# A change to a kernel

A Trainium2 kernel in raw Bass. Each change is traced through the code before it is run; then its result is given, and at the end why.

## The inputs

From the reference program:

~~~python
D_MODEL = 1024
BATCH = 1
SEQ = 256
DEPTH = 1
GRID_W = 64
CTX_LEN = 256
N_BRANCH = 3
BRANCH_WIDTH = D_MODEL // 2
POOL_WINDOWS = (2, 4, 8, 16)
POOL_GROUPS = len(POOL_WINDOWS)
POOL_GROUP_DIM = BRANCH_WIDTH // POOL_GROUPS
DIFF_HEAD_DIM = 64
DIFF_HEADS = BRANCH_WIDTH // (2 * DIFF_HEAD_DIM)
DIFF_V_DIM = 2 * DIFF_HEAD_DIM
DIFF_QK_WIDTH = DIFF_HEADS * 2 * DIFF_HEAD_DIM
DIFF_V_WIDTH = DIFF_HEADS * DIFF_V_DIM
ROPE_AXIS_FREQS = DIFF_HEAD_DIM // 4
ROPE_THETA = 10000.0
Q_BLOCK = 128
RWKV_HEAD = 64
RWKV_HEADS = BRANCH_WIDTH // RWKV_HEAD
RWKV_WIDTH = RWKV_HEADS * RWKV_HEAD
DECAY_LORA = 64
AAA_LORA = 64
GATE_LORA = 128
RWKV_SPLITS = (RWKV_WIDTH, RWKV_WIDTH, RWKV_WIDTH, 2 * DECAY_LORA, 2 * AAA_LORA, GATE_LORA)
RWKV_IN = 3 * RWKV_WIDTH + 2 * DECAY_LORA + 2 * AAA_LORA + GATE_LORA
IN_SPLITS = (BRANCH_WIDTH, DIFF_QK_WIDTH, DIFF_QK_WIDTH, DIFF_V_WIDTH, RWKV_IN, N_BRANCH * D_MODEL)
N_GROUPS = 4
EXPERTS_PER_GROUP = 8
TOP_K = 2
N_MOD = 6
def setup_inputs(seed=0):
    out = dict(first_inputs(seed))
    for name, value in second_inputs(seed + 1).items():
        if name != "x":
            out[name + "_2"] = value
    return out
def setup_inputs(seed=0):
    import zlib
    import numpy as np
    out = dict(_drawn_inputs(seed))
    spreads = {}
    factors = {'norm1_g': 2.801,
     'pool_scale': 2.903,
     'q_norm_g': 6.383,
     'k_norm_g': 5.819,
     'lambda_qk': 8.0,
     'subln_g': 4.424,
     'decay_w2': 4.473,
     'aaa_a2': 3.102,
     'k_k': 3.183,
     'gn_w': 6.814,
     'gn_b': 7.977,
     'mla_q_norm_2': 8.0,
     'mla_kv_norm_2': 8.0,
     'na_rel_bias_2': 28.394,
     'swa_sinks_2': 56.404}
    for name, (base, spread) in spreads.items():
        noise = np.random.default_rng([zlib.crc32(name.encode()), seed]).standard_normal(out[name].shape)
        drawn = base * np.exp(spread * noise) if base else spread * noise
        out[name] = jnp.asarray(drawn.astype(out[name].dtype))
    for name, factor in factors.items():
        out[name] = (out[name] * factor).astype(out[name].dtype)
    return out
~~~

## The kernel

This version passes the check below. Parts that the changes do not touch are left out, as marked.

~~~python
import math
from contextlib import ExitStack
import numpy as np
import concourse.bass as bass
from concourse import mybir
F32 = mybir.dt.float32
U32 = mybir.dt.uint32
I32 = mybir.dt.int32
ALU = mybir.AluOpType
ACT = mybir.ActivationFunctionType
AX = mybir.AxisListType.X
P = 128
D = 1024
KD = D // P
SEQ = 256
CTX = 256
T = CTX + SEQ
LAT = slice(CTX, T)
# ... lines 19 to 23 left out
CH = 64
NCH = T // CH
NE, NG, EPG = 32, 4, 8
SLOTS = 64
# ... lines 28 to 35 left out
TILE = 2048
UPT = TILE // P
RING = 6
# ... lines 39 to 59 left out
def constants():
    eye = np.eye(P, dtype=np.float32)
    i, j = np.arange(P)[:, None], np.arange(P)[None, :]
    c = {}
    c["ident"] = eye
    c["ones"] = np.ones((P, P), np.float32)
    c["blk"] = (i // 64 == j // 64).astype(np.float32)
    c["cos64"], c["sin64"], c["perm64"] = _rope(32, 64)
    c["cos32"], c["sin32"], c["perm32"] = _rope(16, 32)
# ... lines 69 to 81 stand in the diff
    q, k = np.arange(SEQ)[:, None], np.arange(SEQ)[None, :]
    far = np.where(np.abs(q - k) <= 128, 0.0, NEG).astype(np.float32)
    c["swa"] = np.concatenate([far[:P], far[P:]], 1)
    c["number"] = np.arange(P, dtype=np.float32)[:, None]
    cnt = []
    for w in POOL_WINDOWS:
        lo = np.clip(np.arange(SEQ) - w // 2, 0, SEQ - 1)
        hi = np.clip(np.arange(SEQ) + w // 2 - 1, 0, SEQ - 1)
# ... lines 90 to 92 left out
def offsets(widths):
    out, at = {}, 0
# ... lines 95 to 99 left out
CONST_WIDTHS = [(n, v.shape[1]) for n, v in constants().items() if n not in LATE]
CONST_AT, CONST_W = offsets(CONST_WIDTHS)
# ... lines 102 to 110 left out
SW_W = max(SW1_W, SW2_W)
# ... lines 112 to 127 left out
class Side:
    def __init__(self, nc, eng, name, full, back, chain, reads, named):
        self.nc, self.eng, self.name = nc, eng, name
        self.full, self.back, self.chain = full, back, chain
        self.reads, self.named = reads, named
        self.n_back = self.n_chain = self.n_read = 0
        self.own = {}
        self.base, self.it, self.step = {}, None, {}
    def at(self, key, value):
        if self.it is None or key not in self.step:
            return value
        return value + self.it * self.step[key]
    def take(self):
        bank, n = self.reads[self.n_read]
        self.n_read += 1
        self.eng.wait_ge(self.full, self.at("full", n))
        return bank
    def gives(self, ins):
        ins.then_inc(self.back, 1)
        self.n_back += 1
        self.eng.wait_ge(self.back, self.at("back_" + self.name, self.n_back))
    def given(self, ins):
        ins.then_inc(self.back, 1)
        self.n_back += 1
    def does(self, ins):
        ins.then_inc(self.chain, 1)
        self.n_chain += 1
        self.eng.wait_ge(self.chain, self.at("chain_" + self.name, self.n_chain))
    def signals(self, ins, name):
        sem = self.named(name)
        ins.then_inc(sem, 1)
        self.own[name] = self.own.get(name, 0) + 1
        self.eng.wait_ge(sem, self.at(name, self.own[name]))
def build(nc, dram, out):
    with ExitStack() as ctx:
        def sb(name, cols, dt=F32):
            return ctx.enter_context(nc.sbuf_tensor(name, [P, cols], dt))
        sems = {}
        def S(name):
            if name not in sems:
                sems[name] = ctx.enter_context(nc.semaphore(name))
            return sems[name]
        ring = sb("ring", RING * TILE)
# ... lines 171 to 173 left out
        con = sb("con", CONST_W)
        sw = sb("sw", SW_W)
# ... lines 176 to 187 left out
        MX, LM, GNC = 148, 80, 96
        neglam = small[:, LM + 4:LM + 5]
# ... lines 190 to 196 stand in the diff
            o, w = CONST_AT[name]
            return con[:, o:o + w]
# ... lines 199 to 201 left out
        def region(base, cols, pattern=None, **kw):
            v = arena[:, base:base + cols]
            return v.rearrange(pattern, **kw) if pattern else v
        slots_x = [ring[:, i * TILE:(i + 1) * TILE] if i < RING else region(EXTRA + (i - RING) * TILE, TILE)
                   for i in range(BODY)]
        id2 = C("eye64")
# ... lines 208 to 210 left out
        full, chain = S("product_complete"), {n: S(f"{n}_step") for n in ("act", "dve")}
        back = {n: S(f"{n}_gave_back") for n in ("act", "dve")}
        ring_full = [S(f"weights_in_{i}") for i in range(RING)]
        full_x, back_x = S("expert_product_complete"), {n: S(f"{n}_gave_back_expert") for n in ("act", "dve")}
        ring_x = [S(f"expert_weights_in_{i}") for i in range(BODY)]
        ORDER = ("act", "dve", "dve", "dve", "dve", "dve", "act", "act", "act", "dve", "dve", "act")
# ... lines 217 to 222 left out
        reads = {"act": [], "dve": []}
        tile_free = []
# ... lines 225 to 239 left out
        LW = region(0, 4096, "p (x t) -> p x t", x=8)
        AG = region(4096, 4096, "p (x t) -> p x t", x=8)
        ARL = region(8192, 4096, "p (x c n) -> p x c n", x=8, c=4)
        ARC = region(12288, 2048, "p (x c n) -> p x c n", x=8, c=4)
        u_r = region(14336, 1024, "p (j t) -> p j t", j=4)
        u_k = region(15360, 2048, "p (j t) -> p j t", j=4)
        u_v = region(17408, 2048, "p (j t) -> p j t", j=4)
        u_w, u_a, u_g = region(19456, 512), region(19968, 512), region(20480, 256)
        KK = region(20736, 2048, "p (j t) -> p j t", j=4)
        TMP = 22784
# ... lines 250 to 267 stand in the diff
        ysq = region(9216, 1024, "p (x n) -> p x n", x=16)
        sig = region(0, 6 * 256, "p (x t) -> p x t", x=6)
# ... lines 270 to 315 left out
        dstd = region(ATT + 5120, 1024, "p (h t) -> p h t", h=4)
        RKs = region(19456, 1024, "p (j t) -> p j t", j=4)
# ... lines 318 to 326 stand in the diff
            return dict(p=at(1024 * (u % 3)), t=at(3072 + 1024 * (u % 2)),
                        nm=small[:, MX + 8 * (u % 4):MX + 8 * (u % 4) + 2],
# ... lines 329 to 331 left out
        def pair(u, base, qk, nk, pv, to, bias=None, sink=None, comb=False, need=()):
            return dict(work(u, base), qk=qk, nk=nk, pv=pv, out=to, bias=bias, sink=sink, comb=comb, need=need)
        HALF = (slice(0, 64), slice(64, 128))
# ... lines 335 to 370 left out
        def barrier(side, name, k):
            me = side if isinstance(side, str) else side.name
            eng = {"pe": nc.tensor, "act": nc.scalar, "dve": nc.vector}[me]
            if me != "pe":
                if side.n_back:
                    eng.wait_ge(side.back, side.n_back)
# ... lines 377 to 379 left out
            for other in ("pe", "act", "dve"):
                if other != me:
# ... lines 382 to 390 stand in the diff
                    return v
# ... lines 392 to 401 stand in the diff
                b, reader = j
# ... lines 403 to 410 stand in the diff
                        pe.wait_ge(st["back"][w], at("back_" + w, gave[w]))
            def unit(n=1):
                u = st["unit"]
                t, o = divmod(u, UPT)
                assert o + n <= UPT
                if o == 0:
                    pe.wait_ge(st["ring"][t % len(st["ring"])], at("tile", 16 * (t // len(st["ring"]) + 1)))
# ... lines 418 to 424 left out
            def mm(o, l, r, start, stop, **kw):
                return nc.tensor.matmul(o, l, r, start=start, stop=stop, **kw)
            def phase(k):
                if st["n"]:
                    pe.wait_ge(full, st["n"])
# ... lines 430 to 436 left out
            def modulation(x, of, cond, flush=True):
# ... lines 438 to 449 left out
                if k < KD - 1:
                    last.then_inc(full, 1)
# ... lines 452 to 489 left out
            def attention(name, pairs):
                n = len(pairs)
                turned = {}
                scored[name] = []
                for u in range(n + 3):
                    if u < n:
                        it = pairs[u]
                        for sem, count in it["need"]:
                            pe.wait_ge(S(sem), count)
# ... lines 499 to 589 left out
            for x in range(8):
# ... lines 591 to 600 left out
                src = q_in[:, x, :] if x < 4 else k_in[:, x - 4, LAT]
# ... lines 602 to 642 left out
            def quad(o, l, r, start=True, stop=True):
                for hh in range(2):
                    h = slice(64 * hh, 64 * hh + 64)
                    last = mm(o[h], l[h], r[h], start, stop)
# ... lines 647 to 774 stand in the diff
            for half in range(2):
                j = job("dve")
                b = banks[j[0]][:, :].rearrange("p (j c n) -> p j c n", j=2, c=4)
                for j2 in range(2):
                    for c in range(4):
                        last = quad(b[:, j2, c, :], ysum[:, c, 2 * half + j2, :], id2)
# ... lines 781 to 825 left out
            pe.wait_ge(S("counted"), 1)
# ... lines 827 to 864 left out
            marks["gathered"] = dict(gave)
            drained()
            n_rounds = rounds(pe)
            outer = (dict(st), dict(gave))
# ... lines 869 to 875 stand in the diff
                    j = job(reader)
                    for t in range(tiles):
                        ws = [[unit(4) for _ in range(4)] for x in range(2)]
                        for k in range(4):
                            for x in range(2):
                                c = (4 * t + k) * PAIR + SLOTS * x
                                last = mm(banks[j[0]][SLOTS * x:SLOTS * (x + 1), :], src[:, c:c + SLOTS], ws[x][k],
                                          t + k == 0, 4 * t + k == 4 * tiles - 1)
                        if t < tiles - 1:
                            last.then_inc(st["full"], 1)
# ... lines 886 to 890 left out
                pe.wait_ge(st["back"]["dve"], at("back_dve", marks["expert"]["dve"]))
                scatter(0)
                two_experts("dve", hte, 2)
                product = gave["dve"]
                scatter(1)
                pe.wait_ge(st["back"]["dve"], at("back_dve", product))
# ... lines 897 to 900 left out
                turned = gave["act"]
                pe.wait_ge(S("selected"), it + 2)
                gather(0)
                pe.wait_ge(st["back"]["act"], at("back_act", turned))
# ... lines 905 to 910 left out
                gather(1)
            assert st["n"] == 2 * PER["n"] and len(free_x) == BODY
# ... lines 913 to 919 stand in the diff
            scatter(1)
            drained("dve")
# ... lines 922 to 963 left out
            for who in up:
                pe.wait_ge(back[who], up[who])
# ... lines 966 to 992 left out
            for x in range(9):
                src = okk[:, LAT] if x == 8 else oq[:, x, :]
# ... lines 995 to 1015 left out
        def _(act):
# ... lines 1017 to 1020 left out
            act.dma_start(con[:, 0:2 * P], dram["con"][:, 0:2 * P]).then_inc(S("params_in"), 16)
            act.dma_start(arena[:, ATT:ATT + 4096], dram["xin"]).then_inc(S("x_in"), 16)
            act.dma_start(con[:, 2 * P:CONST_W], dram["con"][:, 2 * P:CONST_W]).then_inc(S("tables_in"), 16)
            act.wait_ge(S("params_in"), 32)
            def norm(name, sq, cols, after=None, lead=0):
                n = cols.stop - cols.start
                for k in range(KD):
                    if after:
                        act.wait_ge(back["dve"], marks[after]["dve"] + k + 1)
# ... lines 1030 to 1032 left out
            def modulate(name, cols, shift):
                for k in range(KD):
                    if name != "n1":
                        act.wait_ge(S("scaled_" + name), k + 1)
                    for x in ((0, 1) if cols.start == 0 else (0,)):
# ... lines 1038 to 1040 left out
                        ins = f(A[:, k, seg], A[:, k, seg], ACT.Identity, bias=bias, scale=sc)
# ... lines 1042 to 1079 left out
            act.wait_ge(back["act"], a.n_back)
            norm("n1", sq_t, slice(0, T))
            act.dma_start(sw[:, 0:SW1_W], dram["sw1"]).then_inc(S("small_in"), 16)
# ... lines 1083 to 1093 left out
            for x in range(8):
                n = SEQ if x < 4 else T
                src = q_in[:, x, :] if x < 4 else k_in[:, x - 4, :]
                if x >= 2:
                    act.wait_ge(S("qk_normed"), x - 1)
                act.wait_ge(back["act"], a.n_back)
# ... lines 1100 to 1130 left out
            for x in range(8):
                act.wait_ge(S("cumulated"), x + 1)
                f(dch[:, x, :], tots[:, x, :], ACT.Exp, scale=LOG_DECAY)
                f(e1, cumt, ACT.Exp, scale=LOG_DECAY)
                f(e2, e4, ACT.Exp, scale=LOG_DECAY)
                a.signals(f(e3, cumt, ACT.Exp, scale=-LOG_DECAY), "exps")
                if x in (2, 5, 7):
# ... lines 1138 to 1162 stand in the diff
            barrier(a, "", 3)
            for i in range(3 * KD):
# ... lines 1165 to 1167 left out
                a.given(f(sig[:, i % 6, :], b[:, 0:SEQ], ACT.Sigmoid))
            norm("n2", sq_m, LAT, after="res_n2")
# ... lines 1170 to 1204 left out
            act.dma_start(sw[:, 0:SW2_W], dram["sw2"]).then_inc(S("small_in"), 16)
            act.dma_start(arena[:, 20480:22528], dram["xin2"]).then_inc(S("x2_in"), 16)
            copies(KD, lambda k: H[:, k, 0:CTX])
            act.wait_ge(back["act"], a.n_back)
# ... lines 1209 to 1215 left out
            for x in range(3):
                src = pq[:, x, :] if x < 2 else ckv
# ... lines 1218 to 1236 left out
            def ffn(n, name):
                for g in range(FT):
                    if g >= 2:
                        act.wait_ge(back["dve"], marks[name]["dve"] + g - 1)
# ... lines 1241 to 1260 left out
            act.wait_ge(back["act"], a.n_back)
# ... lines 1262 to 1264 left out
        def _(dve):
# ... lines 1266 to 1268 left out
            ADD, SUB, MUL, MAX, EQ = ALU.add, ALU.subtract, ALU.mult, ALU.max, ALU.is_equal
# ... lines 1270 to 1390 left out
            def unit_keys(jt):
                dve.wait_ge(back["act"], marks["keys_rooted"][jt])
# ... lines 1393 to 1396 left out
            def shift(m):
                b = v.take()
                if m < 4:
                    dst, src = u_r[:, m, :], b[:, 0:SEQ]
                elif m == RW_G:
                    dst, src = u_g, b[:, LAT]
                else:
                    dst = (u_k[:, m - 4, :] if m < 8 else u_v[:, m - 8, :] if m < 12 else u_w if m == RW_W else u_a)
                    src = b[:, :]
# ... lines 1406 to 1412 left out
            for x in range(8):
                n = SEQ if x < 4 else T
                src = q_in[:, x, :] if x < 4 else k_in[:, x - 4, :]
                lat = q_in[:, x, :] if x < 4 else k_in[:, x - 4, LAT]
                r = rs2[:, x % 2, 0:n]
                dve.wait_ge(back["act"], marks["qk_rooted"][x])
# ... lines 1419 to 1435 left out
            for h in range(4):
                dve.wait_ge(back["act"], marks["diffnorm"]["act"] + h + 1)
# ... lines 1438 to 1444 left out
            dve.wait_ge(back["act"], marks["lora"]["act"] + 16)
# ... lines 1446 to 1452 left out
            for x in range(8):
# ... lines 1454 to 1458 left out
                if d == 0:
                    ins = tt(e4, cumt, lw, SUB)
                else:
                    v.does(tt(l3, tots[:, x, :].unsqueeze(2).broadcast_to((P, NCH, CH)), c3, SUB))
                    ins = tt(cumt, e4, lw, ADD)
# ... lines 1464 to 1482 left out
            def modulate_later():
                x = next(later)
                if x <= ADA:
                    modulation(x, mod2a, Q("mod_b0", 0, 96))
                else:
                    modulation(x - ADA, mod2b, Q("mod_b1", 0, 96))
            for step in range(NCH):
# ... lines 1490 to 1533 stand in the diff
            b16 = lambda z: z.unsqueeze(2).broadcast_to((P, 16, 64))
            v.does(V.tensor_reduce(mean, y16, AX, ADD))
# ... lines 1536 to 1542 left out
            for half in range(2):
                b = v.take()[:, :].rearrange("p (j t) -> p j t", j=2)
                for x in range(2):
                    jt = 2 * half + x
                    ins = ts(rwo[:, jt, :], b[:, x, :], Q("gn_w", jt), Q("gn_b", jt), MUL, ADD)
# ... lines 1548 to 1554 left out
            for m in range(KD):
                for n in range(3):
                    i = 3 * m + n
                    b = v.take()
                    dve.wait_ge(back["act"], marks["merge"]["act"] + i + 1)
                    s_ = sig[:, i % 6, :]
                    v.gives(tt(s_, s_, b[:, 0:SEQ], MUL))
                    if n == 0:
                        ins = V.tensor_copy(merged[:, m, :], s_)
                    else:
                        ins = tt(merged[:, m, :], merged[:, m, :], s_, ADD)
                    v.signals(ins, "branch_mixed")
            def residual(m, part, cols, x=None):
# ... lines 1568 to 1580 left out
                dve.wait_ge(back["dve"], v.n_back)
# ... lines 1582 to 1587 left out
            for i in range(2):
# ... lines 1589 to 1614 left out
                o1, o2 = r8[:, 112:144], r8[:, 144:176]
# ... lines 1616 to 1828 left out
    two = lambda a, b: np.stack([col(a), col(b)], 2).reshape(P, -1)
# ... lines 1830 to 1860 left out
    con = constants()
# ... lines 1862 to 1876 left out
~~~

## The check

Each version is built for the chip and then run in the instruction-level simulator with its race detector on. The run must end, and the outputs must be finite and agree with the reference within bounds. A version can fail by a data race, a semaphore race, a deadlock, NaN or inf, wrong values, a read of memory that it has not written, or a refusal by the build. The simulator fills memory that was never written with NaN and refuses most reads of bytes that still belong to an earlier tile.

## Change 1, to the kernel above

~~~diff
--- before.py
+++ after.py
@@ -69,13 +69,13 @@
     c["restart"] = np.tile((np.arange(T) % CH != 0).astype(np.float32), (P, 1))
     a, b = (np.arange(P) % 64)[:, None], np.arange(64)[None, :]
     bd = (a // 32 == b // 32)
-    for d in range(2):
-        before = a < b if d == 0 else a > b
-        upto = a <= b if d == 0 else a >= b
-        after = a > b if d == 0 else a < b
-        c[f"mB{d}"] = np.concatenate([before & bd, upto], 1).astype(np.float32)
-        c[f"mK{d}"] = np.concatenate([before, upto], 1).astype(np.float32)
-        c[f"mA{d}"] = np.concatenate([after & bd, after & ~bd], 1).astype(np.float32)
+    order = [(a < b, a <= b, a > b), (a > b, a >= b, a < b)]
+    for d, (early, upto, late) in enumerate(order):
+        c[f"mB{d}"] = np.concatenate([early & bd, upto], 1).astype(np.float32)
+    for d, (early, upto, late) in enumerate(order):
+        c[f"mK{d}"] = np.concatenate([early, upto], 1).astype(np.float32)
+    for d, (early, upto, late) in enumerate(order):
+        c[f"mA{d}"] = np.concatenate([late & bd, late & ~bd], 1).astype(np.float32)
     c["eye64"] = (a == b).astype(np.float32)
     c["tri"] = (i < j).astype(np.float32)
     c["iota"] = np.tile(np.arange(SLOTS, dtype=np.float32), (P, 1))
@@ -190,7 +190,9 @@
         c0t = small[:, 128:143]
         oneka = small[:, 144:148]
         negsink = small[:, 64:80]
-        banks = [ctx.enter_context(nc.psum_tensor(f"bank{i}", [P, 512], F32)) for i in range(8)]
+        psum = ctx.enter_context(nc.psum_tensor("bank", [P, 8 * 512], F32))
+        banks = [psum[:, 512 * i:512 * (i + 1)] for i in range(8)]
+        twin = [psum[:, 1024 * i:1024 * (i + 1)].rearrange("p (d n) -> p d n", d=2) for i in range(3)]
         H = Ht[:, :].rearrange("p (k t) -> p k t", k=KD)
         A = At[:, :].rearrange("p (k t) -> p k t", k=KD)
         def C(name):
@@ -250,18 +252,19 @@
         cumt, e1, e2, e3, e4 = (region(TMP + 512 * i, 512) for i in range(5))
         dch = small[:, 0:64].rearrange("p (x c) -> p x c", x=8)
         g_out = A[:, 0:4, 0:CTX]
-        SC = {}
-        for d, spans in enumerate((((15360, 2048), (19456, 1280)), ((20736, 2048), (22784, 2560)))):
-            o, o2 = spans[0][0], spans[1][0]
-            SC[d] = dict(
-                BM=region(o, 512, "p (j n) -> p j n", j=4), KM=region(o + 512, 512, "p (j n) -> p j n", j=4),
-                MA=region(o + 1024, 512, "p (j n) -> p j n", j=4),
-                Ad=region(o + 1536, 256, "p (j n) -> p j n", j=4), Ao=region(o + 1792, 256, "p (j n) -> p j n", j=4),
-                bt=region(o2, 256, "p (j n) -> p j n", j=4), kt=region(o2 + 256, 256, "p (j n) -> p j n", j=4),
-                vt=region(o2 + 512, 256, "p (j n) -> p j n", j=4), Pt=region(o2 + 768, 256, "p (j n) -> p j n", j=4),
-                X=region(o2 + 1024, 256, "p (j n) -> p j n", j=4))
-            SC[d]["Uu"] = SC[d]["MA"][:, :, 0:64]
-            SC[d]["state"] = sw[:, 1024 + 256 * d:1280 + 256 * d].rearrange("p (j n) -> p j n", j=4)
+        def of_jt(base, n):
+            return region(base, 8 * n, "p (d j n) -> p d j n", d=2, j=4)
+        SC = 19456
+        BM, KM, MA = of_jt(SC, 128), of_jt(SC + 1024, 128), of_jt(SC + 2048, 128)
+        Ad, Ao = of_jt(SC + 3072, 64), of_jt(SC + 3584, 64)
+        bt, kt, vt = (of_jt(SC + 4096 + 512 * i, 64) for i in range(3))
+        bkv = region(SC + 4096, 1536, "p (w d m) -> p d w m", w=3, d=2)
+        Pt, X = of_jt(15360, 64), of_jt(15872, 64)
+        Uu = MA[:, :, :, 0:64]
+        state = sw[:, 1024:1536].rearrange("p (d j n) -> p d j n", d=2, j=4)
+        def both(name):
+            o, w = CONST_AT[name + "0"]
+            return con[:, o:o + 2 * w].rearrange("p (d n) -> p d n", d=2)
         ysum = sw[:, 0:1024].rearrange("p (c j n) -> p c j n", c=4, j=4)
         rk_t = u_r
         rwo = region(8192, 1024, "p (j t) -> p j t", j=4)
@@ -318,9 +321,6 @@
         bon = region(10240, 256)
         rtmp = region(ATT2, 256)
         cnt_c, swa_c = region(16640, 1024), region(5120, 512)
-        def ktvt(d):
-            o = 19456 if d == 0 else 22784
-            return region(o + 256, 512)
         marks = {}
         def work(u, base):
             at = lambda o: [region(base + o + 512 * i, 512) for i in range(2)]
@@ -382,9 +382,9 @@
                     eng.wait_ge(S(f"{other}_at_phase"), k)
         @block.tensor
         def _(pe):
-            st = {"n": 0, "rr": 0, "unit": 0, "loop": None, "banks": 8, "full": full, "back": back, "ring": ring_full, "free": tile_free}
+            st = {"n": 0, "rr": 0, "unit": 0, "loop": None, "banks": 8, "twin": 0, "single": None, "full": full, "back": back, "ring": ring_full, "free": tile_free}
             gave = {"act": 0, "dve": 0}
-            last_user = [None] * 8
+            last_user = [[] for _ in range(8)]
             tpos = {"base": 0}
             def at(key, v):
                 if st["loop"] is None:
@@ -392,10 +392,9 @@
                 it, step = st["loop"]
                 return v + it * step[key]
             def job(reader, own=False):
-                b = 7 if own else st["rr"] % st["banks"]
+                b = 7 if own else st["rr"] % st["banks"] if st["single"] is None else st["single"]
                 st["rr"] += not own
-                if last_user[b] is not None:
-                    who, n = last_user[b]
+                for who, n in last_user[b]:
                     pe.wait_ge(st["back"][who], at("back_" + who, n))
                 return b, reader
             def done(j, last):
@@ -403,8 +402,23 @@
                 last.then_inc(st["full"], 1)
                 st["n"] += 1
                 gave[reader] += 1
-                last_user[b] = (reader, gave[reader])
+                last_user[b] = [(reader, gave[reader])]
                 reads[reader].append((banks[b], st["n"]))
+            def twin_job(*readers):
+                i = st["twin"] % 3
+                st["twin"] += 1
+                for who, n in last_user[2 * i]:
+                    pe.wait_ge(back[who], n)
+                return i, readers
+            def twin_done(j, last):
+                i, readers = j
+                last.then_inc(full, 1)
+                st["n"] += 1
+                for who in readers:
+                    gave[who] += 1
+                    reads[who].append((twin[i], st["n"]))
+                last_user[2 * i] = last_user[2 * i + 1] = [(who, gave[who]) for who in readers]
+                return dict(gave)
             def drained(*who):
                 for w in who or ("act", "dve"):
                     if gave[w]:
@@ -647,128 +661,136 @@
                 return last
             later = iter(range(ADA, 2 * ADA + 1))
             modulate_later = lambda: modulation(next(later), 2 * ADA, cond2)
+            def four(o, l, r, flip=True, start=True, stop=True):
+                for d in range(2):
+                    for hh in range(2):
+                        to = hh ^ 1 if d and flip else hh
+                        last = mm(o[d][HALF[to]], l[d][HALF[hh]], r[d][HALF[hh]], start, stop)
+                return last
+            def ready(counts, *who):
+                for w in who:
+                    pe.wait_ge(back[w], counts[w])
+            GROUPS = ((0, 1), (2, 3))
+            st["single"] = 6
+            for b in range(6):
+                for who, n in last_user[b]:
+                    pe.wait_ge(back[who], n)
+                last_user[b] = []
+            of = lambda z, *at: [z[(slice(None), d) + at] for d in range(2)]
+            eyes = [id2, id2]
             for step in range(NCH):
                 lat = step >= NCH // 2
                 cs = [step, (3 - step) if not lat else (NCH - 1 - (step - 4))]
                 two = 128 if lat else 64
-                def ar(d, jt, c):
-                    x = 4 * d + jt
-                    return ARL[:, x, c - 4, :] if lat else ARC[:, x, c, :]
-                tk = lambda c: slice(c * CH, (c + 1) * CH)
-                ready = {}
-                marks["step", step] = dict(gave)
-                for d in range(2):
-                    c = cs[d]
-                    for src in (AG, LW):
-                        j = job("dve")
-                        b = banks[j[0]][:, :].rearrange("p (j n) -> p j n", j=4)
-                        for jt in range(4):
-                            last = quad(b[:, jt, 0:two], src[:, 4 * d + jt, tk(c)], ar(d, jt, c))
-                        done(j, last)
-                    j = job("dve")
-                    b = banks[j[0]][:, :].rearrange("p (x j n) -> p x j n", x=2, j=4)
-                    for jt in range(4):
-                        quad(b[:, 0, jt, :], ar(d, jt, c)[:, 0:64], AG[:, 4 * d + jt, tk(c)])
-                        last = quad(b[:, 1, jt, :], AG[:, 4 * d + jt, tk(c)], id2)
-                    done(j, last)
-                    j = job("act")
-                    b = banks[j[0]][:, :].rearrange("p (x j n) -> p x j n", x=2, j=4)
-                    for jt in range(4):
-                        quad(b[:, 0, jt, :], LW[:, 4 * d + jt, tk(c)], id2)
-                        last = quad(b[:, 1, jt, :], u_v[:, jt, tk(c)], id2)
-                    done(j, last)
-                    ready[d] = dict(gave)
+                tk = [slice(c * CH, (c + 1) * CH) for c in cs]
+                of_x = lambda z, jt: [z[:, 4 * d + jt, tk[d]] for d in range(2)]
+                def ar(jt, lo, hi):
+                    return [(ARL[:, 4 * d + jt, cs[d] - 4, lo:hi] if lat else ARC[:, 4 * d + jt, cs[d], lo:hi])
+                            for d in range(2)]
+                made = {}
+                for g, jts in enumerate(GROUPS):
+                    j = twin_job("dve")
+                    b = twin[j[0]]
+                    for i, jt in enumerate(jts):
+                        four(of(b, slice(i * P, i * P + two)), of_x(AG, jt), ar(jt, 0, two))
+                        last = four(of(b, slice(256 + i * P, 256 + i * P + two)), of_x(LW, jt), ar(jt, 0, two))
+                    twin_done(j, last)
+                    j = twin_job("dve", "act")
+                    b = twin[j[0]]
+                    for i, jt in enumerate(jts):
+                        part = lambda w: of(b, slice(w * P + i * 64, w * P + i * 64 + 64))
+                        four(part(0), ar(jt, 0, 64), of_x(AG, jt))
+                        four(part(1), of_x(AG, jt), eyes)
+                        four(part(2), of_x(LW, jt), eyes)
+                        last = four(part(3), [u_v[:, jt, tk[d]] for d in range(2)], eyes)
+                    made[g] = twin_done(j, last)
+                    marks["turned", step, g] = made[g]["dve"]
                 for level in range(5):
-                    for d in range(2):
-                        w = SC[d]
-                        for who in ready[d]:
-                            pe.wait_ge(back[who], ready[d][who])
+                    for g, jts in enumerate(GROUPS):
+                        if level == 0:
+                            pe.wait_ge(S("masked"), 2 * step + g + 1)
+                        else:
+                            ready(made[g], "act", "dve")
+                        if level == 1:
+                            pe.wait_ge(S("begun"), 2 * step + g + 1)
                         if level > 0:
-                            j = job("dve")
-                            b = banks[j[0]][:, 0:256].rearrange("p (j n) -> p j n", j=4)
-                            for jt in range(4):
-                                last = quad(b[:, jt, :], w["MA"][:, jt, 64:128], w["Pt"][:, jt, :])
-                            done(j, last)
+                            j = twin_job("dve")
+                            b = twin[j[0]]
+                            for i, jt in enumerate(jts):
+                                o = of(b, slice(i * 64, i * 64 + 64))
+                                four(o, of(MA, jt, slice(64, 128)), of(Pt, jt), stop=False)
+                                last = four(o, eyes, of(Pt, jt), start=False)
+                            made[g] = twin_done(j, last)
                         if level < 4:
-                            j = job("act")
-                            b = banks[j[0]][:, :].rearrange("p (j n) -> p j n", j=4)
-                            for jt in range(4):
-                                mk = w["BM"][:, jt, 0:64] if level == 0 else w["MA"][:, jt, 0:64]
-                                ak = w["Ad"][:, jt, :] if level == 0 else w["MA"][:, jt, 64:128]
+                            j = twin_job("act")
+                            b = twin[j[0]]
+                            for i, jt in enumerate(jts):
+                                mk = of(BM, jt, slice(0, 64)) if level == 0 else of(MA, jt, slice(0, 64))
+                                ak = of(Ad, jt) if level == 0 else of(MA, jt, slice(64, 128))
                                 if level < 3:
-                                    quad(b[:, jt, 0:64], ak, mk)
-                                last = quad(b[:, jt, 64:128], mk, ak)
-                            done(j, last)
-                        ready[d] = dict(gave)
+                                    four(of(b, slice(i * P, i * P + 64)), ak, mk, flip=level > 0)
+                                last = four(of(b, slice(i * P + 64, i * P + P)), mk, ak, flip=level > 0)
+                            made[g] = twin_done(j, last)
                     if level % 2:
                         modulate_later()
-                for d in range(2):
-                    w = SC[d]
-                    pe.wait_ge(back["dve"], ready[d]["dve"])
-                    j = job("act")
-                    b = banks[j[0]][:, :].rearrange("p (j n) -> p j n", j=4)
+                for g, jts in enumerate(GROUPS):
+                    ready(made[g], "dve")
+                    j = twin_job("act")
+                    b = twin[j[0]]
+                    for i, jt in enumerate(jts):
+                        four(of(b, slice(i * P, i * P + 64)), of(Ao, jt), of(Pt, jt))
+                        last = four(of(b, slice(i * P + 64, i * P + P)), of(Pt, jt), eyes)
+                    made[g] = twin_done(j, last)
+                for g, jts in enumerate(GROUPS):
+                    ready(made[g], "act")
+                    j = twin_job("dve")
+                    b = twin[j[0]]
+                    for i, jt in enumerate(jts):
+                        last = four(of(b, slice(i * 64, i * 64 + 64)), of(MA, jt, slice(64, 128)), of(MA, jt, slice(0, 64)))
+                    made[g] = twin_done(j, last)
+                modulate_later()
+                entered = {}
+                for g, jts in enumerate(GROUPS):
+                    if step:
+                        pe.wait_ge(S("state_ready"), 2 * (step - 1) + g + 1)
+                    j = twin_job("act")
+                    b = twin[j[0]]
+                    for i, jt in enumerate(jts):
+                        o = of(b, slice(i * 64, i * 64 + 64))
+                        if step:
+                            four(o, ar(jt, 0, 64), of(state, jt), stop=False)
+                        last = four(o, of(KM, jt, slice(0, 64)), of(vt, jt), flip=False, start=not step)
+                    entered[g] = twin_done(j, last)
+                for g, jts in enumerate(GROUPS):
+                    ready(entered[g], "act")
+                    ready(made[g], "dve")
+                    j = twin_job("act")
+                    b = twin[j[0]]
+                    for i, jt in enumerate(jts):
+                        last = four(of(b, slice(i * 64, i * 64 + 64)), of(Pt, jt), of(X, jt), flip=False)
+                    made[g] = twin_done(j, last)
+                if lat:
+                    ready(made[0], "act")
+                    ready(made[1], "act")
+                    j = twin_job("dve")
+                    b = twin[j[0]]
                     for jt in range(4):
-                        quad(b[:, jt, 0:64], w["Ao"][:, jt, :], w["Pt"][:, jt, :])
-                        last = quad(b[:, jt, 64:128], w["Pt"][:, jt, :], id2)
-                    done(j, last)
-                    ready[d] = dict(gave)
-                for d in range(2):
-                    w = SC[d]
-                    pe.wait_ge(back["act"], ready[d]["act"])
-                    j = job("dve")
-                    b = banks[j[0]][:, 0:256].rearrange("p (j n) -> p j n", j=4)
-                    for jt in range(4):
-                        last = quad(b[:, jt, :], w["MA"][:, jt, 64:128], w["MA"][:, jt, 0:64])
-                    done(j, last)
-                    ready[d] = dict(gave)
-                modulate_later()
-                ready_x, ready_u = {}, {}
-                for d in range(2):
-                    w, c = SC[d], cs[d]
-                    if step:
-                        pe.wait_ge(S("state_ready"), 2 * (step - 1) + d + 1)
-                    j = job("act")
-                    b = banks[j[0]][:, 0:256].rearrange("p (j n) -> p j n", j=4)
-                    for jt in range(4):
-                        for hh in range(2):
-                            h = slice(64 * hh, 64 * hh + 64)
-                            if step:
-                                mm(b[h, jt, :], ar(d, jt, c)[h, 0:64], w["state"][h, jt, :], True, False)
-                            last = mm(b[h, jt, :], w["KM"][h, jt, 0:64], w["vt"][h, jt, :], not step, True)
-                    done(j, last)
-                    ready_x[d] = gave["act"]
-                for d in range(2):
-                    w = SC[d]
-                    pe.wait_ge(back["act"], ready_x[d])
-                    pe.wait_ge(back["dve"], ready[d]["dve"])
-                    j = job("act")
-                    b = banks[j[0]][:, 0:256].rearrange("p (j n) -> p j n", j=4)
-                    for jt in range(4):
-                        last = quad(b[:, jt, :], w["Pt"][:, jt, :], w["X"][:, jt, :])
-                    done(j, last)
-                    ready_u[d] = gave["act"]
-                for d in range(2):
-                    w, c = SC[d], cs[d]
-                    pe.wait_ge(back["act"], ready_u[d])
-                    if lat:
-                        j = job("dve")
-                        b = banks[j[0]][:, 0:256].rearrange("p (j n) -> p j n", j=4)
-                        for jt in range(4):
-                            for hh in range(2):
-                                h = slice(64 * hh, 64 * hh + 64)
-                                mm(b[h, jt, :], ar(d, jt, c)[h, 64:128], w["state"][h, jt, :], True, False)
-                                mm(b[h, jt, :], w["BM"][h, jt, 64:128], w["Uu"][h, jt, :], False, False)
-                                last = mm(b[h, jt, :], w["KM"][h, jt, 64:128], w["vt"][h, jt, :], False, True)
-                        done(j, last)
-                    if step < NCH - 1:
-                        j = job("dve")
-                        b = banks[j[0]][:, 0:256].rearrange("p (j n) -> p j n", j=4)
-                        for jt in range(4):
-                            for hh in range(2):
-                                h = slice(64 * hh, 64 * hh + 64)
-                                mm(b[h, jt, :], w["bt"][h, jt, :], w["Uu"][h, jt, :], True, False)
-                                last = mm(b[h, jt, :], w["kt"][h, jt, :], w["vt"][h, jt, :], False, True)
-                        done(j, last)
+                        o = of(b, slice(jt * 64, jt * 64 + 64))
+                        four(o, ar(jt, 64, 128), of(state, jt), flip=False, stop=False)
+                        four(o, of(BM, jt, slice(64, 128)), of(Uu, jt), start=False, stop=False)
+                        last = four(o, of(KM, jt, slice(64, 128)), of(vt, jt), start=False)
+                    twin_done(j, last)
+                if step < NCH - 1:
+                    for g, jts in enumerate(GROUPS):
+                        ready(made[g], "act")
+                        j = twin_job("dve")
+                        b = twin[j[0]]
+                        for i, jt in enumerate(jts):
+                            o = of(b, slice(i * 64, i * 64 + 64))
+                            four(o, of(bt, jt), of(Uu, jt), stop=False)
+                            last = four(o, of(kt, jt), of(vt, jt), start=False)
+                        twin_done(j, last)
+            st["single"] = None
             modulate_later()
             st["banks"] = 8
             pe.wait_ge(S("y_normed"), 1)
@@ -869,7 +891,7 @@
             st.update(n=PER["n"], unit=0, rr=0, full=full_x, back=back_x, ring=ring_x, free=free_x)
             gave.update(act=PER["act"], dve=PER["dve"])
             for x, who in enumerate(ORDER):
-                last_user[x % 8] = (who, ORDER[:x + 1].count(who))
+                last_user[x % 8] = [(who, ORDER[:x + 1].count(who))]
             with nc.tensor.Fori(0, n_rounds) as it:
                 st["loop"] = (it, {"back_act": PER["act"], "back_dve": PER["dve"], "tile": 16})
                 def two_experts(reader, src, tiles):
@@ -913,7 +935,7 @@
             assert all(gave[w] == 2 * PER[w] for w in gave)
             st.update(outer[0])
             gave.update(outer[1])
-            last_user[:] = [None] * 8
+            last_user[:] = [[] for _ in range(8)]
             for who in ("act", "dve"):
                 pe.wait_ge(back_x[who], n_rounds * PER[who] + PER[who])
             scatter(0)
@@ -1138,25 +1160,34 @@
                     modulation(KD - 1)
             barrier(a, "", 2)
             later = iter(range(ADA, 2 * ADA))
+            pairs_of = lambda z, g: z[:, :, 2 * g:2 * g + 2, :]
+            flat = lambda z, g: pairs_of(z, g).rearrange("p d j n -> p d (j n)")
             for step in range(NCH):
-                for d in range(2):
+                for g in range(2):
                     b = a.take()
-                    a.given(f(ktvt(d), b[:, :], ACT.Copy))
+                    act.wait_ge(back["dve"], marks["turned", step, g])
+                    a.given(f(bkv[:, :, :, g * P:(g + 1) * P], b[:, :, P:512].rearrange("p d (w m) -> p d w m", w=3),
+                              ACT.Copy))
                 for level in range(4):
-                    for d in range(2):
-                        b = a.take()[:, :].rearrange("p (j n) -> p j n", j=4)
-                        lo = 0 if level < 3 else 64
-                        a.given(f(SC[d]["MA"][:, :, lo:128], b[:, :, lo:128], ACT.Copy))
+                    for g in range(2):
+                        b = a.take()
+                        if level < 3:
+                            a.given(f(flat(MA, g), b[:, :, 0:256], ACT.Copy))
+                        else:
+                            a.given(f(pairs_of(MA, g)[:, :, :, 64:128],
+                                      b[:, :, 0:256].rearrange("p d (j n) -> p d j n", j=2)[:, :, :, 64:128], ACT.Copy))
                     if level % 2:
                         modulation(next(later))
-                for d in range(2):
-                    b = a.take()[:, :].rearrange("p (j n) -> p j n", j=4)
-                    a.given(f(SC[d]["MA"], b, ACT.Copy))
+                for g in range(2):
+                    b = a.take()
+                    a.given(f(flat(MA, g), b[:, :, 0:256], ACT.Copy))
                 modulation(next(later))
-                for key in ("X", "Uu"):
-                    for d in range(2):
-                        b = a.take()[:, 0:256].rearrange("p (j n) -> p j n", j=4)
-                        a.given(f(SC[d][key], b, ACT.Copy))
+                for g in range(2):
+                    b = a.take()
+                    a.given(f(flat(X, g), b[:, :, 0:P], ACT.Copy))
+                for g in range(2):
+                    b = a.take()
+                    a.given(f(pairs_of(Uu, g), b[:, :, 0:P].rearrange("p d (j n) -> p d j n", j=2), ACT.Copy))
             act.wait_ge(S("y_var"), 1)
             a.signals(f(small[:, GNC:GNC + 16], small[:, GNC:GNC + 16], ACT.Sqrt, bias=eps_c[:, 1:2], scale=1.0 / 64),
                       "y_std")
@@ -1490,44 +1521,48 @@
                 lat = step >= NCH // 2
                 cs = [step, (3 - step) if not lat else (NCH - 1 - (step - 4))]
                 two = 128 if lat else 64
-                bc = lambda mk: mk.unsqueeze(1).broadcast_to((P, 4, mk.shape[1]))
-                j4 = lambda b, n=512: b[:, 0:n].rearrange("p (j n) -> p j n", j=4)
-                for d in range(2):
-                    w = SC[d]
+                of_two = lambda b, lo, n: b[:, :, lo:lo + 2 * n].rearrange("p d (j n) -> p d j n", j=2)
+                bc = lambda mk: mk.unsqueeze(2).broadcast_to((P, 2, 2, mk.shape[2]))
+                eye = C("eye64").unsqueeze(1).unsqueeze(1).broadcast_to((P, 2, 2, 64))
+                pick = lambda z, g: z[:, :, 2 * g:2 * g + 2, :]
+                for g in range(2):
                     b = v.take()
-                    v.gives(tt(w["BM"][:, :, 0:two], j4(b)[:, :, 0:two], bc(C(f"mB{d}")[:, 0:two]), MUL))
-                    tt(w["Pt"], w["BM"][:, :, 0:64], bc(C("eye64")), ADD)
+                    mB, mK, mA = both("mB"), both("mK"), both("mA")
+                    v.does(tt(pick(BM, g)[:, :, :, 0:two], of_two(b, 0, 128)[:, :, :, 0:two], bc(mB[:, :, 0:two]), MUL))
+                    v.given(tt(pick(KM, g)[:, :, :, 0:two], of_two(b, 256, 128)[:, :, :, 0:two],
+                               bc(mK[:, :, 0:two]), MUL))
                     b = v.take()
-                    v.given(tt(w["KM"][:, :, 0:two], j4(b)[:, :, 0:two], bc(C(f"mK{d}")[:, 0:two]), MUL))
-                    b = v.take()
-                    tt(w["Ad"], j4(b, 256), bc(C(f"mA{d}")[:, 0:64]), MUL)
-                    tt(w["Ao"], j4(b, 256), bc(C(f"mA{d}")[:, 64:128]), MUL)
-                    v.given(V.tensor_copy(w["bt"], b[:, 256:512].rearrange("p (j n) -> p j n", j=4)))
-                dve.wait_ge(back["dve"], v.n_back)
-                for level in range(1, 6):
-                    for d in range(2):
+                    tt(pick(Ad, g), of_two(b, 0, 64), bc(mA[:, :, 0:64]), MUL).then_inc(S("masked"), 1)
+                    v.given(tt(pick(Ao, g), of_two(b, 0, 64), bc(mA[:, :, 64:128]), MUL))
+                    tt(pick(Pt, g), pick(BM, g)[:, :, :, 0:64], eye, ADD).then_inc(S("begun"), 1)
+                for level in range(5):
+                    for g in range(2) if level else ():
                         b = v.take()
-                        v.gives(tt(SC[d]["Pt"], SC[d]["Pt"], j4(b, 256), ADD))
+                        v.given(V.tensor_copy(pick(Pt, g), of_two(b, 0, 64)))
                     if level % 2:
                         modulate_later()
-                for d in range(2):
-                    w, c = SC[d], cs[d]
-                    if lat:
+                for g in range(2):
+                    b = v.take()
+                    v.given(tt(pick(Pt, g), pick(Pt, g), of_two(b, 0, 64), ADD))
+                modulate_later()
+                if lat:
+                    b = v.take()
+                    for d in range(2):
+                        y, new = ysum[:, cs[d] - 4, :, :], b[:, d, 0:256].rearrange("p (j n) -> p j n", j=4)
+                        ins = V.tensor_copy(y, new) if step < 6 else tt(y, y, new, ADD)
+                    v.given(ins)
+                if step < NCH - 1:
+                    for g in range(2):
                         b = v.take()
-                        y = ysum[:, c - 4, :, :]
-                        if step < 6:
-                            v.gives(V.tensor_copy(y, j4(b, 256)))
+                        s2 = pick(state, g)
+                        if step:
+                            v.gives(tt(s2, s2, of_two(b, 0, 64), ADD))
                         else:
-                            v.gives(tt(y, y, j4(b, 256), ADD))
-                    if step < NCH - 1:
-                        b = v.take()
-                        dd = dch[:, 4 * d:4 * d + 4, c].unsqueeze(2).broadcast_to((P, 4, 64))
-                        if step:
-                            v.gives(tt(w["state"], w["state"], j4(b, 256), ADD))
-                            v.signals(tt(w["state"], w["state"], dd, MUL), "state_ready")
-                        else:
-                            v.gives(V.tensor_copy(w["state"], j4(b, 256)))
-                            v.signals(tt(w["state"], w["state"], dd, MUL), "state_ready")
+                            v.gives(V.tensor_copy(s2, of_two(b, 0, 64)))
+                        for d in range(2):
+                            dd = dch[:, 4 * d + 2 * g:4 * d + 2 * g + 2, cs[d]].unsqueeze(2).broadcast_to((P, 2, 64))
+                            ins = tt(s2[:, d], s2[:, d], dd, MUL)
+                        ins.then_inc(S("state_ready"), 1)
             modulate_later()
             y16 = sw[:, 0:1024].rearrange("p (x n) -> p x n", x=16)
             mean, var = small[:, GNC + 16:GNC + 32], small[:, GNC:GNC + 16]
~~~

### Trace

1. Hunks in order.
   - Constants: mask columns regrouped as mB0 mB1, mK0 mK1, mA0 mA1.
   - PSUM: one `bank` tensor; `banks` become slices, and `twin[0..2]` are bank pairs 0-1, 2-3, 4-5.
   - Scan buffers: new places at 15360..16384 and 19456..25088, with `state` in sw 1024:1536.
   - `ktvt` removed.
   - PE: `last_user` holds lists; `twin_job`/`twin_done` and `single` added.
   - PE scan: rewritten over groups of jt, with `four` and flipped halves.
   - Expert loop: `last_user` as lists.
   - ACT scan: `bkv`, MA, X, Uu.
   - DVE scan: semaphores `masked` and `begun`, fewer waits, `state_ready` per group.

2. Constants. `both("mB")` takes `2 * w` columns from mB0. CONST_WIDTHS follows dictionary order, so mB1 is next to mB0, and likewise for mK and mA. Each mask is 128 wide, giving [P, 2, 128]. The formulas are unchanged. `bc` makes [P,2,1,n] and broadcasts it to [P,2,2,n]. Closed by the three separate loops.

3. Space. BM is 19456..20480, KM ..21504, MA ..22528, Ad ..23040, Ao ..23552, and bt/kt/vt ..25088. Pt is 15360..15872 and X ..16384. The old spans were 15360..17408 and 19456..25344, so every new byte lies in old scan space and `u_v` at 17408..19456 is untouched. `bkv` has w stride 512 and d stride 256, the same as `of_jt(SC + 4096 + 512 * i, 64)`. Columns `g*P:(g+1)*P` are two jt of 64. PSUM parts 1, 2, 3 go to bt, kt, vt in that order. Closed.

4. Do the flipped halves stay consistent for d=1? Call a normal half N and an exchanged one F. AG, LW, ar and u_v are N, so BM, KM, Ad, Ao, bt, kt and vt are F, and Pt = BM + eye is F.
   - Level 0 uses `flip=level > 0`, which is False, so MA is F.
   - Level 1: MA F with Pt F gives Pt N; MA becomes N. Level 2 gives both F, level 3 both N, and level 4 gives Pt F from N operands.
   - Last correction: Ao F with Pt F gives MA N; MA times MA gives F, added to Pt F.
   - X: ar N with state N flips to F, and KM F with vt F, `flip=False`, gives F. U, unflipped, is F.
   - y: ar and state unflipped N; BM with Uu flips to N; KM with vt flips to N. State: bt with Uu flips to N.
   
   All sums meet on equal halves. The masks depend on `np.arange(P) % 64`, so the exchange does not alter them.

5. Accumulation flags. The Trainium skill's PSUM page says `first_mm` clears bits over the whole bank times the quadrants written. Does a later start break an open group? In each `for i, jt` trip, `four(o, ..., stop=False)` is followed by the `start=False` call before the next jt starts. Groups are closed one after another in a bank and half. At step 0, X uses `start=not step`, which is True. Closed.

6. X and y add into one region of the d=1 bank from two row tiles, the flipped and the unflipped. The same page warns that different row tiles must not access a bank at the same time and leaves that to software. The two writes are on one PE queue, with the two d=0 matmuls and one d=1 matmul between them for a given half. Matmuls start and complete in program order by that page, so the sums are ordered. Whether overlapping tiles are checked is not shown. This stays a small risk.

7. Reader order. PE first phase per g: one job for dve, then one for (dve, act). DVE takes two per g and ACT one. Levels: PE gives act jobs at 0..3 and dve jobs at 1..4. ACT loops `range(4)`, and DVE loops `range(5)` with nothing at 0. Modulation falls after levels 1 and 3, and after the last Pt correction, on all three engines. Then X, X, U, U for act; y, then state twice for dve. Each taken job gets one `gives` or `given`, so counts agree with `gave`.

8. Shared twin. DVE reads columns 0:128 and ACT 128:512 of the same two banks. Reads by both at once would be a bank collision. ACT waits `marks["turned", step, g]`, the dve count after this job, which is raised by the Ao instruction. Ad is ahead of Ao in a strict FIFO. Reuse waits for both readers through `last_user[2 * i]`. Closed.

9. Semaphores by number. Step 0: `masked` reaches 1 for g=0 and 2 for g=1, and PE waits `2 * step + g + 1`, also 1 and 2. Step 3: 7 and 8. Step 7: 15 and 16. `begun` is the same. `state_ready` reaches 2 after step 0; step 1 waits 1 and 2; step 7 waits 13 and 14, which step 6 gives. PE's fourth first-phase job reuses the first twin and waits for KM only, which DVE gives without any later PE job. No cycle appears.

10. Data waits. BM is complete by `v.does` before Pt reads it. Level 0 needs BM and Ad, covered by `masked`. Level 1 adds `begun` and `ready(made[g], "act", "dve")`, whose cumulative counts cover KM, Ao and bkv. The Pt copy at level 1 follows `begun` through PE. U waits for X by `entered` and for Pt by `made`. MA and Uu are overwritten only after `take`, which follows every earlier PE read. Closed.

11. State. `v.gives` orders the add before both multiplies. Only the d=1 multiply increments; d=0 is ahead in the FIFO. The next DVE read follows PE's wait on `state_ready`. y reads state before the state job in PE order, so the overwrite after that job's `take` is safe.

12. ysum. Step 4 writes chunks 0 and 3, step 5 writes 1 and 2, step 6 adds to 2 and 1, and step 7 adds to 3 and 0. Step 5's `given` precedes step 6's add through PE's cumulative dve waits. After step 7 only `modulate_later()` stands between `v.given(ins)` and `V.tensor_reduce(mean, y16, AX, ADD)`, where the old code used `gives`. The vector page warns that FIFO alone does not make such a read safe. The body of DVE's `modulation` is left out; a `gives` in it would wait for all counts. The printed lines do not decide this, so it remains the leading risk.

13. Legality. Operands have at most three free dimensions (d, j, n), which fits the 3-D tensor_tensor patterns. A read over two banks by one instruction is allowed on trn2. Tiles (0,64) and (64,0) are on legal strips. Within the scan's steps modulation uses bank 6 or 7, and the wait over banks 0..5 precedes the twins. Afterwards `last_user` covers the twins for ordinary jobs. No stale name shows in the printed lines.

14. Weighing. No certain fault was found. The riskiest new access is the ysum reduction, possibly closed by the unseen modulation, and then the mixed row tiles of step 6. The shared twin is closed by `act.wait_ge(back["dve"], marks["turned", step, g])`. The forecast is a pass, with a data race as the main alternative.

Verdict before the run: it passes the check (chance of passing: 72 in 100).

### Result

The version failed with a data race.

~~~text
PsumBankConflict: PSUM bank conflict (core 0): PE WRITE(bank) and the earlier PE WRITE(bank) both use PSUM bank 1, partitions 0-31, and nothing orders them: the earlier instruction is PE instruction #1508 and engine PE is only synchronized with PE instructions through #1484. PSUM collision: two Tensor Engine matmuls from different row tiles (stationary operands at SBUF partitions 64 and 0, tiling mode 64x64) write the same PSUM bank quadrant (partitions 0-63 and 0-63) without ordering. The PE array runs different row tiles of one tiling mode concurrently; on trn2 this is NRT error 1004 (PSUM_COLLISION) at 4 or more fp32 columns per matmul and silently wrong sums at 1-2 columns.
Prior Instruction I-1955 :  PE Matmult out=[dt.float32@bank_set+512:[[4096, 64], [1, 64]]] in=[dt.float32@sw_set+165120:[[2560, 64], [1, 64]], dt.float32@arena_set+1635456:[[25344, 64], [1, 64]]] start_tensor_calc=True stop_tensor_calc=False tile_size=(64, 64) tile_position=(64, 0) 
Current Instruction I-1958 :  PE Matmult out=[dt.float32@bank_set+512:[[4096, 64], [1, 64]]] in=[dt.float32@arena_set+24832:[[25344, 64], [1, 64]], dt.float32@arena_set+20992:[[25344, 64], [1, 64]]] start_tensor_calc=False stop_tensor_calc=True tile_size=(64, 64) tile_position=(0, 0) 
~~~

## Trying a fix

Step 6 names this hazard. In bank 1, I-1955 (`state`, tile_position (64, 0)) and I-1958 (`KM`, tile_position (0, 0)) belong to X; PE is synchronized only through #1484. X and y both need a completion wait at every change of flip; queue order is insufficient.

~~~diff
--- before.py
+++ after.py
@@ -668,4 +668,13 @@
                         last = mm(o[d][HALF[to]], l[d][HALF[hh]], r[d][HALF[hh]], start, stop)
                 return last
+            turns = [0]
+            def mixed(o, terms):
+                for k, (l, r, flip) in enumerate(terms):
+                    if k and flip != terms[k - 1][2]:
+                        turns[0] += 1
+                        last.then_inc(S("row_tiles_turned"), 1)
+                        pe.wait_ge(S("row_tiles_turned"), turns[0])
+                    last = four(o, l, r, flip=flip, start=k == 0, stop=k == len(terms) - 1)
+                return last
             def ready(counts, *who):
                 for w in who:
@@ -758,7 +767,7 @@
                     for i, jt in enumerate(jts):
                         o = of(b, slice(i * 64, i * 64 + 64))
-                        if step:
-                            four(o, ar(jt, 0, 64), of(state, jt), stop=False)
-                        last = four(o, of(KM, jt, slice(0, 64)), of(vt, jt), flip=False, start=not step)
+                        terms = [(ar(jt, 0, 64), of(state, jt), True)] if step else []
+                        terms.append((of(KM, jt, slice(0, 64)), of(vt, jt), False))
+                        last = mixed(o, terms[::-1] if i else terms)
                     entered[g] = twin_done(j, last)
                 for g, jts in enumerate(GROUPS):
@@ -777,7 +786,8 @@
                     for jt in range(4):
                         o = of(b, slice(jt * 64, jt * 64 + 64))
-                        four(o, ar(jt, 64, 128), of(state, jt), flip=False, stop=False)
-                        four(o, of(BM, jt, slice(64, 128)), of(Uu, jt), start=False, stop=False)
-                        last = four(o, of(KM, jt, slice(64, 128)), of(vt, jt), start=False)
+                        terms = [(ar(jt, 64, 128), of(state, jt), False),
+                                 (of(BM, jt, slice(64, 128)), of(Uu, jt), True),
+                                 (of(KM, jt, slice(64, 128)), of(vt, jt), True)]
+                        last = mixed(o, terms[::-1] if jt % 2 else terms)
                     twin_done(j, last)
                 if step < NCH - 1:
~~~

Each change of row tile inside a jt now waits for the preceding matmul. Reversing every second jt keeps the same row tiles across the jt boundary, and each accumulation still closes before the next starts. The increment never shares a matmul with `full`. One semaphore is added, and its waits depend only on PE. The unwaited `ysum` reduction of step 12 may still fail, but a pass is more likely. Chance of passing: 72 in 100.

The patched version passed the check.

The pass confirms that a completion wait at each change of row tile removes the reported conflict, and that `start` and `stop` still hold in the reversed order. It was not run on a chip. The patch cures the fault in X and y and keeps the flipped halves. At each turn the d=0 matmuls, whose row tiles do not change, wait too. The race detector reported nothing at `ysum`, which the patch leaves alone.

## Why change 1 failed

The deciding rule is on the Trainium skill's PSUM page and in the message: matmuls from different row tiles of one tiling mode must not write one bank and quadrant at the same time, and software must order them.

Before the change, X and y used the same half `h` for both operands and for the output. Each half of a bank then had one row tile throughout a product, so queue order was enough. The default `flip=True` beside `flip=False` ended that for d=1.

The fault can occur on a chip: that page measured error 1004 at 4 or more fp32 columns, and these matmuls have 64. Whether this pair, with two matmuls between, would overlap on a chip was not measured.

The trace in hindsight. Step 6 stood on the fault and ranked it too low. It restated the row-tile warning, then reduced it to "a small risk" with "Matmuls start and complete in program order by that page, so the sums are ordered." Completion in order does not keep two matmuls from overlapping. The TensorE page describes matmuls of different row tiles running concurrently with starts about 4 ns apart.

The spacing was also miscounted: between I-1955 and I-1958 there are two d=0 matmuls and no d=1 matmul. For the other half of the bank there are two of each. `to = hh ^ 1 if d and flip else hh`, set beside `flip=False` on the second call, shows it.

Step 4 checked that the halves agree in value and did not ask which row tile wrote them. Step 12 called the `ysum` read the leading risk. The patched version passed with that read unchanged, so likely the left-out body of DVE's `modulation` orders it. Step 14 kept the ranking of steps 6 and 12, with `ysum` first, and so forecast a pass.

To carry over. When a change lets matmuls from different row tiles of one tiling mode write one PSUM bank and quadrant, whether in one accumulation group or at other columns of the bank, check for a completion wait or an explicit drain between the row tiles. Queue order on TensorE does not satisfy that rule.
